# Rescheduling of the second layer's weight and key loads on the sync engine's queue

A Trainium2 kernel in raw Bass, reviewed for correctness before it was run.

## The reference

~~~python
import jax, jax.numpy as jnp
from jax import lax
import numpy as np
D_MODEL = 1024
BATCH = 1
SEQ = 512
DEPTH = 2
DEC_BATCH = 1
DEC_SEQ = 32
PAST_LEN = 256
CHUNK = 64
D_MIX = D_MODEL
D_POOL = D_MIX // 4
POOL_WINDOWS = (2, 4, 8, 16)
POOL_GROUP = D_POOL // len(POOL_WINDOWS)
POOL_HIST = max(POOL_WINDOWS) - 1
D_CONF = (D_MIX - D_POOL) // 2
CONF_WIDTH = 31
D_SC = D_MIX - D_POOL - D_CONF
SC_WIDTH = 3
D_IN = D_POOL + 2 * D_CONF + 3 * D_SC
PEER_HEADS = 8
PEER_NKEYS = 128
PEER_EXPERTS = PEER_NKEYS * PEER_NKEYS
PEER_TOPK = 16
PEER_DKEY = 128
PEER_DHALF = PEER_DKEY // 2
PEER_BLOCK = 128
EPS = 1e-6
kernel_name = 'hybrid_pool_conformer_shortconv_peer_step'
def rms_norm(x, g):
    xf = x.astype(jnp.float32)
    y = xf * lax.rsqrt(jnp.mean(xf * xf, axis=-1, keepdims=True) + EPS)
    return (y * g.astype(jnp.float32)).astype(x.dtype)
def layer_norm(x, g, b):
    xf = x.astype(jnp.float32)
    mu = jnp.mean(xf, axis=-1, keepdims=True)
    var = jnp.mean(jnp.square(xf - mu), axis=-1, keepdims=True)
    y = (xf - mu) * lax.rsqrt(var + EPS)
    return (y * g.astype(jnp.float32) + b.astype(jnp.float32)).astype(x.dtype)
def causal_depthwise(z, hist, w):
    width = w.shape[0]
    zp = jnp.concatenate([hist.astype(z.dtype), z], axis=1)
    y = lax.conv_general_dilated(zp, w[:, None, :].astype(z.dtype), window_strides=(1,), padding='VALID',
                                 dimension_numbers=('NWC', 'WIO', 'NWC'), feature_group_count=z.shape[-1])
    return y, zp[:, zp.shape[1] - (width - 1):]
def pool_mixer(u, hist, start, w_pool, scale):
    bsz, L, _ = u.shape
    up = jnp.concatenate([hist.astype(u.dtype), u], axis=1)
    csp = jnp.pad(jnp.cumsum(up.astype(jnp.float32), axis=1), ((0, 0), (1, 0), (0, 0)))
    pos = jnp.arange(L, dtype=jnp.float32) + start
    off = POOL_HIST + 1
    parts = []
    for g, w in enumerate(POOL_WINDOWS):
        sl = slice(g * POOL_GROUP, (g + 1) * POOL_GROUP)
        s = csp[:, off:off + L, sl] - csp[:, off - w:off - w + L, sl]
        cnt = jnp.minimum(pos + 1.0, float(w))
        parts.append(s / cnt[None, :, None])
    mean = jnp.concatenate(parts, axis=-1)
    d = (mean - u.astype(jnp.float32)).astype(u.dtype).reshape(bsz, L, len(POOL_WINDOWS), POOL_GROUP)
    y = jnp.einsum('blgc,gcd->blgd', d, w_pool).reshape(bsz, L, D_POOL) * scale
    return y, up[:, up.shape[1] - POOL_HIST:]
def mixer(h, hist_pool, hist_dw, hist_sc, start, w_in, w_pool, pool_scale, w_dw, b_dw, ln_g, ln_b, w_sc, w_out):
    p = h @ w_in
    cuts = [D_POOL, D_POOL + D_CONF, D_POOL + 2 * D_CONF, D_POOL + 2 * D_CONF + D_SC, D_POOL + 2 * D_CONF + 2 * D_SC]
    u_pool, c_val, c_gate, s_h, s_b, s_c = jnp.split(p, cuts, axis=-1)
    y_a, nh_pool = pool_mixer(u_pool, hist_pool, start, w_pool, pool_scale)
    z = c_val * jax.nn.sigmoid(c_gate)
    zc, nh_dw = causal_depthwise(z, hist_dw, w_dw)
    y_b = jax.nn.silu(layer_norm(zc + b_dw, ln_g, ln_b))
    ys, nh_sc = causal_depthwise(s_c * s_h, hist_sc, w_sc)
    y_c = s_b * ys
    out = jnp.concatenate([y_a, y_b, y_c], axis=-1) @ w_out
    return out, nh_pool, nh_dw, nh_sc
def peer(h, w_q, sub_keys, expert_u, expert_v):
    bsz, L, D = h.shape
    T = bsz * L
    t = h.reshape(T, D)
    q = (t @ w_q).reshape(T, PEER_HEADS, 2, PEER_DHALF)
    s = jnp.einsum('thpd,hpnd->thpn', q, sub_keys)
    ts, ti = lax.top_k(s, PEER_TOPK)
    cand_s = (ts[:, :, 0, :, None] + ts[:, :, 1, None, :]).reshape(T, PEER_HEADS, PEER_TOPK * PEER_TOPK)
    cand_i = (ti[:, :, 0, :, None] * PEER_NKEYS + ti[:, :, 1, None, :]).reshape(T, PEER_HEADS, PEER_TOPK * PEER_TOPK)
    best_s, best_j = lax.top_k(cand_s, PEER_TOPK)
    ids = jnp.take_along_axis(cand_i, best_j, axis=-1)
    gates = jax.nn.softmax(best_s.astype(jnp.float32), axis=-1).astype(h.dtype)
    blk = min(PEER_BLOCK, T)
    nblk = -(-T // blk)
    pad = nblk * blk - T
    tb = jnp.pad(t, ((0, pad), (0, 0))).reshape(nblk, blk, D)
    ib = jnp.pad(ids, ((0, pad), (0, 0), (0, 0))).reshape(nblk, blk, PEER_HEADS, PEER_TOPK)
    gb = jnp.pad(gates, ((0, pad), (0, 0), (0, 0))).reshape(nblk, blk, PEER_HEADS, PEER_TOPK)
    def expert_block(args):
        xb, idb, gtb = args
        act = jax.nn.gelu(jnp.einsum('td,thkd->thk', xb, expert_u[idb]), approximate=False)
        return jnp.einsum('thk,thkd->td', gtb * act, expert_v[idb])
    out = lax.map(expert_block, (tb, ib, gb)).reshape(nblk * blk, D)[:T]
    return out.reshape(bsz, L, D)
def setup_inputs(seed: int = 0) -> dict:
    key = jax.random.key(seed)
    ks = jax.random.split(key, 24)
    def nrm(k, shape, scale):
        return jax.random.normal(k, shape, jnp.float32) * scale
    return {
        'x_prompt': nrm(ks[0], (BATCH, SEQ, D_MODEL), 1.0),
        'x_sample': nrm(ks[1], (DEC_BATCH, DEC_SEQ, D_MODEL), 1.0),
        'state_pool': nrm(ks[2], (DEPTH, DEC_BATCH, POOL_HIST, D_POOL), 1.0),
        'state_dwconv': nrm(ks[3], (DEPTH, DEC_BATCH, CONF_WIDTH - 1, D_CONF), 0.5),
        'state_shortconv': nrm(ks[4], (DEPTH, DEC_BATCH, SC_WIDTH - 1, D_SC), 1.0),
        'g_mix': 1.0 + nrm(ks[5], (DEPTH, D_MODEL), 0.02),
        'w_in': nrm(ks[6], (DEPTH, D_MODEL, D_IN), D_MODEL ** -0.5),
        'w_pool': nrm(ks[7], (DEPTH, len(POOL_WINDOWS), POOL_GROUP, POOL_GROUP), POOL_GROUP ** -0.5),
        'pool_scale': 1.0 + nrm(ks[8], (DEPTH, D_POOL), 0.02),
        'w_dw': nrm(ks[9], (DEPTH, CONF_WIDTH, D_CONF), CONF_WIDTH ** -0.5),
        'b_dw': nrm(ks[10], (DEPTH, D_CONF), 0.02),
        'ln_g': 1.0 + nrm(ks[11], (DEPTH, D_CONF), 0.02),
        'ln_b': nrm(ks[12], (DEPTH, D_CONF), 0.02),
        'w_sc': nrm(ks[13], (DEPTH, SC_WIDTH, D_SC), SC_WIDTH ** -0.5),
        'w_out': nrm(ks[14], (DEPTH, D_MIX, D_MODEL), D_MIX ** -0.5),
        'g_ffn': 1.0 + nrm(ks[15], (DEPTH, D_MODEL), 0.02),
        'w_q': nrm(ks[16], (DEPTH, D_MODEL, PEER_HEADS * PEER_DKEY), D_MODEL ** -0.5),
        'sub_keys': nrm(ks[17], (DEPTH, PEER_HEADS, 2, PEER_NKEYS, PEER_DHALF), PEER_DHALF ** -0.5),
        'expert_u': nrm(ks[18], (DEPTH, PEER_EXPERTS, D_MODEL), D_MODEL ** -0.5),
        'expert_v': nrm(ks[19], (DEPTH, PEER_EXPERTS, D_MODEL), PEER_HEADS ** -0.5),
        'g_final': 1.0 + nrm(ks[20], (D_MODEL,), 0.02),
    }
def reference(x_prompt, x_sample, state_pool, state_dwconv, state_shortconv, g_mix, w_in, w_pool, pool_scale,
              w_dw, b_dw, ln_g, ln_b, w_sc, w_out, g_ffn, w_q, sub_keys, expert_u, expert_v, g_final):
    xp, xs = x_prompt, x_sample
    bp = x_prompt.shape[0]
    zp_pool = jnp.zeros((bp, POOL_HIST, D_POOL), x_prompt.dtype)
    zp_dw = jnp.zeros((bp, CONF_WIDTH - 1, D_CONF), x_prompt.dtype)
    zp_sc = jnp.zeros((bp, SC_WIDTH - 1, D_SC), x_prompt.dtype)
    pool_p, dw_p, sc_p, pool_s, dw_s, sc_s = [], [], [], [], [], []
    for l in range(DEPTH):
        m, a, b, c = mixer(rms_norm(xp, g_mix[l]), zp_pool, zp_dw, zp_sc, 0, w_in[l], w_pool[l], pool_scale[l],
                           w_dw[l], b_dw[l], ln_g[l], ln_b[l], w_sc[l], w_out[l])
        xp = xp + m
        xp = xp + peer(rms_norm(xp, g_ffn[l]), w_q[l], sub_keys[l], expert_u[l], expert_v[l])
        pool_p.append(a); dw_p.append(b); sc_p.append(c)
        m, a, b, c = mixer(rms_norm(xs, g_mix[l]), state_pool[l], state_dwconv[l], state_shortconv[l], PAST_LEN,
                           w_in[l], w_pool[l], pool_scale[l], w_dw[l], b_dw[l], ln_g[l], ln_b[l], w_sc[l], w_out[l])
        xs = xs + m
        xs = xs + peer(rms_norm(xs, g_ffn[l]), w_q[l], sub_keys[l], expert_u[l], expert_v[l])
        pool_s.append(a); dw_s.append(b); sc_s.append(c)
    y_prompt = rms_norm(xp, g_final)
    y_sample = rms_norm(xs, g_final)
    return (y_prompt, y_sample, jnp.stack(pool_p), jnp.stack(dw_p), jnp.stack(sc_p),
            jnp.stack(pool_s), jnp.stack(dw_s), jnp.stack(sc_s))
_drawn_inputs = setup_inputs
def setup_inputs(seed=0):
    import zlib
    import numpy as np
    out = dict(_drawn_inputs(seed))
    spreads = {}
    factors = {'ln_b': 2.804, 'g_final': 2.953}
    for name, (base, spread) in spreads.items():
        noise = np.random.default_rng([zlib.crc32(name.encode()), seed]).standard_normal(out[name].shape)
        drawn = base * np.exp(spread * noise) if base else spread * noise
        out[name] = __import__('jax').numpy.asarray(drawn.astype(out[name].dtype))
    for name, factor in factors.items():
        out[name] = (out[name] * factor).astype(out[name].dtype)
    return out
~~~

## The kernel before

This version passed the check below.

Parts that the change does not touch are left out, as marked.

~~~python
import math
from contextlib import ExitStack
import concourse.bass as bass
from concourse import mybir
ALU = mybir.AluOpType
ACT = mybir.ActivationFunctionType
AX = mybir.AxisListType
F32 = mybir.dt.float32
U32 = mybir.dt.uint32
I32 = mybir.dt.int32
P = 128
RING = 13
GROUP = 8
TICKS = 42
EPS = 1e-6
LOWEST = -3.0e38
NORM, NORM_ROWS, TURN_X, HT_SET, PROJ_A, PROJ_B, GATE_SIGMOID, HISTORY, GLU = 0, 1, 2, 3, 4, 6, 6, 6, 7
CONV, PROJ_C, KEEP_B, POOLING, TURN_B, POOL_MIX, SH_COPY, POOL_KEEP, SHORT, MEAN, CENTRE = 8, 8, 9, 9, 10, 10, 11, 11, 12, 12, 13
OUT_A, OUT_B, SQUARE, VAR, SCALE, SILU, REPEAT, OUT_C, STATES, X1 = 13, 14, 14, 15, 16, 17, 18, 18, 19, 19
STD2, NORM2, TURN_X1, HT2_SET, QUERY, SCORES, ROUTE, FINISH, LOAD_X = 20, 21, 22, 23, 24, 26, 27, 39, 28
TURN_H = 40
CONV_TICKS = 4
EARLY = {ROUTE + 5: (0, 12), ROUTE + 8: (12, 24)}
TAKEN = 24
ORDER = [(0, 0), (0, 1), (0, 2), (0, 3), (0, 4), (1, 0), (1, 1), (1, 4), (1, 2), (1, 3)]
U_WEIGHT = [0, 5, 5, 6, 7, 7, 7, 7, 1, 1, 1, 1, 2] + [5] * 11 + [7, 7, 0, 0] + [0] * 14
V_WEIGHT = [4, 3, 3, 2, 3, 3, 3, 3, 6, 7, 7, 7, 6] + [2] * 11 + [3, 3, 3, 5] + [5] * 11 + [3, 3, 3]
V_FIRST = [0] * 8 + [11, 17, 12, 12, 8, 5, 5, 3, 3, 3, 8, 3, 3, 3, 3, 3, 11, 11, 4] + [9] * 12 + [0, 0, 1]
V_ALONE = [2, 3, 3, 3, 3, 3, 3, 3, 11, 17, 12, 12, 8, 4, 4, 2, 1, 1, 7, 1, 2, 1, 1, 1, 11, 11, 3] + [10] * 12 + [0, 0, 1]
V_OWN = {0: V_FIRST, 4: V_ALONE, 7: V_ALONE}
U_END = [8, 26, 26, 26, 8, 26, 26, 8, 26, 26]
GELU, WEIGH, TURN = 0, 1, 2
AT_ONCE = {GELU: 0, WEIGH: 0, TURN: 1}
V_PLAN = {0: [(10, 42, 0, 0, 96)], 1: [(0, 25, 0, 96, 128), (29, 42, 1, 0, 56)],
          2: [(0, 25, 1, 56, 128), (29, 42, 2, 0, 56)],
          3: [(0, 25, 2, 56, 84), (25, 35, 2, 84, 128)], 4: [(0, 42, 3, 0, 128)],
          5: [(1, 14, 4, 0, 32), (29, 42, 5, 0, 56)],
          6: [(0, 25, 5, 56, 84), (25, 35, 5, 84, 128)], 7: [(0, 42, 6, 0, 128)],
          8: [(1, 14, 7, 0, 32), (29, 42, 8, 0, 56)], 9: [(0, 25, 8, 56, 128), (29, 42, 9, 0, 48)],
          10: [(0, 42, 9, 48, 128)]}
X_PLAN = [("sum", 0, (1, 10), (1, 27)), ("sum", 1, (2, 10), (2, 27)), ("sum", 2, (3, 10), (3, 36)),
          ("sum", 3, (4, 10), (5, 0)), ("sum", 4, (5, 8), (5, 15)), ("sum", 5, (6, 10), (6, 36)),
          ("sum", 6, (7, 10), (8, 0)), ("sum", 7, (8, 8), (8, 15)), ("norm", 5, (9, 2), (9, 4)),
          ("norm", 6, (9, 8), (9, 10)), ("norm", 7, (9, 14), (9, 16)), ("both", 8, (9, 18), (9, 27)),
          ("both", 9, (10, 20), (11, 0))]
SWITCH, SWITCH_W_IN, SWITCH_W_OUT, SWITCH_W_Q = 3, 9, 19, 27
def build(nc, A, O):
    DEPTH, D = A["g_mix"].shape
    SEQ, LS = A["x_prompt"].shape[1], A["x_sample"].shape[1]
    DP, DC, DSC = A["state_pool"].shape[3], A["state_dwconv"].shape[3], A["state_shortconv"].shape[3]
    HP, HC, HS = A["state_pool"].shape[2], A["state_dwconv"].shape[2], A["state_shortconv"].shape[2]
    NE = A["expert_u"].shape[1]
    HEADS, NK, DH = A["sub_keys"].shape[1], A["sub_keys"].shape[3], A["sub_keys"].shape[4]
    TOPK = 16
    KPICK = HEADS * TOPK
    DC8 = D // P
    CP, CC, CS = DP // P, DC // P, DSC // P
    D_IN = DP + 2 * DC + 3 * DSC
    WINDOWS = (2, 4, 8, 16)
    TILES = SEQ // P + 1
    ITEMS = len(ORDER)
    COPIES = P // LS
    SPICK = KPICK // COPIES
    HALVES = 2 * GROUP
    assert (CP, CC, CS, DC8, KPICK, NK, DH, COPIES, SPICK) == (2, 3, 3, 8, 128, 128, 64, 4, 32)
    assert sorted(ORDER) == [(l, k) for l in range(DEPTH) for k in range(TILES)]
    def layer(m):
        return ORDER[m][0]
    def is_sample(m):
        return ORDER[m][1] == TILES - 1
    def first_tile(m):
        return ORDER[m][1] == 0
    def width(m):
        return LS if is_sample(m) else P
    def loads(m):
        return COPIES if is_sample(m) else 1
    def outputs_state(m):
        return ORDER[m][1] >= TILES - 2
    def state_count(m):
        return sum(outputs_state(i) for i in range(m + 1))
    def samples(m):
        return sum(is_sample(i) for i in range(m + 1))
    def pairs(m):
        return 1 if is_sample(m) else HEADS // 2
    def routed(m, pair):
        return sum(pairs(i) for i in range(m)) + pair + 1
    def queried(m):
        return m + HEADS // 2
    def copied(m, q):
        return 2 * m + 3 + q
    def turned(m, q):
        return 2 * (m - 1) + q + 1
    def above(m):
        return ORDER.index((layer(m) - 1, ORDER[m][1]))
    def share(weight, t0, t1, lo, hi, tick):
        if not t0 <= tick < t1:
            return range(0)
        whole = sum(weight[t0:t1])
        return range(*(lo + math.floor((hi - lo) * sum(weight[t0:t]) / whole + 1e-9) for t in (tick, tick + 1)))
    def picks(n):
        return SPICK if is_sample(n) else KPICK
    def u_at(n, tick):
        return [("u", n, r) for r in share(U_WEIGHT, 0, U_END[n], 0, picks(n), tick)] if 0 <= n < ITEMS else []
    def taken_at(n, tick):
        if n:
            return u_at(n, tick)
        return [("u", 0, r) for r in share(U_WEIGHT, 0, U_END[0], TAKEN, KPICK, tick)]
    def v_at(n, tick):
        weight = V_OWN.get(n, V_WEIGHT)
        return [("v", v, i) for t0, t1, v, lo, hi in V_PLAN.get(n, ()) for i in share(weight, t0, t1, lo, hi, tick)]
    def merged(some, others):
        both = [((i + 0.5) / len(part), p, key) for p, part in enumerate((some, others)) for i, key in enumerate(part)]
        return [key for _, _, key in sorted(both)]
    FETCHES = [key for n in range(ITEMS + 1) for tick in range(TICKS) for key in merged(u_at(n, tick), v_at(n, tick))]
    AT = {key: i for i, key in enumerate(FETCHES)}
    assert len(AT) == sum(picks(v) + width(v) for v in range(ITEMS))
    def landed(engine, key):
        engine.wait_ge(s_row[AT[key] % RING], 16 * (AT[key] // RING + 1))
    def done(engine, key):
        engine.wait_ge(s_free[AT[key] % RING], AT[key] // RING + 1)
    def last_u(n):
        return "u", n, picks(n) - 1
    def last_v(v):
        return "v", v, width(v) - 1
    def place(v, i):
        return (0, i) if is_sample(v) else (i % 4, i // 4)
    GROUPS = [(v, g) for v in range(ITEMS) for g in range(width(v) // GROUP)]
    def groups_at(n, tick):
        after = v_at(n, tick + 1) if tick + 1 < TICKS else v_at(n + 1, 0)
        return [(v, i // GROUP) for _, v, i in after if i % GROUP == 0]
    assert [g for n in range(ITEMS + 1) for tick in range(TICKS) for g in groups_at(n, tick)] == GROUPS
    def ended(n, tick, ago):
        return [n] if n < ITEMS and tick == U_END[n] + (ago if n else AT_ONCE[ago]) else []
    def loads_at(n, tick):
        return [(i, v) for i, (_, v, at, _) in enumerate(X_PLAN) if at == (n, tick)]
    def sums_at(n, tick):
        return [(i, v) for i, (what, v, _, at) in enumerate(X_PLAN) if at == (n, tick) and what != "norm"]
    def norms_at(n, tick):
        return [(i, v) for i, (what, v, _, at) in enumerate(X_PLAN) if at == (n, tick) and what != "sum"]
    SUMS = [v for what, v, _, _ in X_PLAN if what != "norm"]
    NORMS = [v for what, v, _, _ in X_PLAN if what != "sum"]
    assert SUMS == list(range(ITEMS))
    def stored(v):
        return 16 * (X_PLAN.index(next(x for x in X_PLAN if x[0] == "sum" and x[1] == v)) + 1)
    eu = A["expert_u"].rearrange("l e d -> (l e) d")
    ev = A["expert_v"].rearrange("l e d -> (l e) d")
    with ExitStack() as ctx:
        def sb(name, shape, dt=F32):
            return ctx.enter_context(nc.sbuf_tensor(name, shape, dt))
        def ps(name):
            return ctx.enter_context(nc.psum_tensor(name, [P, 1024], F32))
        def sem(name):
            return ctx.enter_context(nc.semaphore(name))
        w_in = sb("w_in_sb", [P, DC8, D_IN])
        w_out = sb("w_out_sb", [P, DC8, D])
        w_q = sb("w_q_sb", [P, DC8, D])
        keys = sb("keys", [P, HEADS, NK])
        rows = sb("rows", [P, RING, D])
        xb = sb("x_mix", [P, D])
# ... lines 160 to 173 left out
        coef = gates
        idf = [gates] + [dots] * (ITEMS - 1)
        best = sb("best", [P, KPICK])
        ident = sb("ident", [P, P])
# ... lines 178 to 187 left out
        x_mid = nc.dram_tensor("x_mid", [SEQ + LS, D], F32).ap()
        keys_1 = nc.dram_tensor("keys_1", [P, HEADS * NK], F32).ap()
        NCH = HC + 1 + 3 + HS + 1
        TAP, BIAS, LNG, LNB, STAP = 0, HC + 1, HC + 2, HC + 3, HC + 4
# ... lines 192 to 227 left out
        TAPS = HC // CONV_TICKS + 1
        def taps_of(tick):
            return range(TAPS * (tick - CONV), min(TAPS * (tick - CONV + 1), HC + 1))
        STATE_CHUNKS = [(ubuf, c, HP) for c in range(CP)] + [(zbuf, c, HC) for c in range(CC)] + \
# ... lines 232 to 251 left out
        s_k1 = sem("second_keys_copied")
        s_k1st = sem("second_keys_stored")
        s_k1ld = sem("second_keys_loaded")
        s_win = [sem(f"w_in_loaded_{j}") for j in range(4)]
        s_wout = sem("w_out_loaded")
        s_wq = sem("w_q_loaded")
        s_pA = sem("first_projection_made")
        s_pBc = sem("second_projection_by_token_copied")
        s_pB = sem("second_projection_turned")
        s_pC = sem("third_projection_made")
        s_mix = sem("x_projected_out")
        s_qry = sem("queries_made")
        s_sc2 = sem("last_scores_made")
        s_hst = sem("states_loaded")
        s_hstT = sem("states_turned")
# ... lines 267 to 282 left out
        s_pd = sem("pool_diff")
        s_ya = sem("pool_mixed")
        s_sh = sem("s_h_copied")
        s_yp = sem("yT_pool_set")
# ... lines 287 to 328 left out
        def x_source(m):
            if layer(m):
                return x_mid[rows_of(m), :]
            if is_sample(m):
                return A["x_sample"][0, :, :]
            return A["x_prompt"][0, m * P:(m + 1) * P, :]
        def x_loads(m):
            return 16 * sum(loads(i) for i in range(m + 1))
        def final_column(v):
            return 4 + 2 * (5, 6, 7, 8, 9).index(v)
        @block.sync
        def _(sp):
            def load_params():
                for l in range(DEPTH):
                    for name, r, n in (("g_mix", 0, DC8), ("g_ffn", DC8, DC8), ("pool_scale", 2 * DC8, CP)):
                        sp.dma_start(rows[r:r + n, 1, l * P:(l + 1) * P],
                                     A[name][l].rearrange("(c p) -> c p", p=P)).then_inc(s_gn, 16)
                for l in range(DEPTH):
                    taps = rows[0:NCH, 0, l * DC:(l + 1) * DC]
                    sp.dma_start(taps[TAP:TAP + HC + 1, :], A["w_dw"][l]).then_inc(s_prm, 16)
                    sp.dma_start(taps[BIAS:BIAS + 1, :], A["b_dw"][l:l + 1, :]).then_inc(s_prm, 16)
                    sp.dma_start(taps[LNG:LNG + 1, :], A["ln_g"][l:l + 1, :]).then_inc(s_prm, 16)
                    sp.dma_start(taps[LNB:LNB + 1, :], A["ln_b"][l:l + 1, :]).then_inc(s_prm, 16)
                    sp.dma_start(taps[STAP:NCH, :], A["w_sc"][l]).then_inc(s_prm, 16)
            def load_w_in(l):
                for j in range(4):
                    sp.dma_start(w_in[:, 2 * j:2 * j + 2, :],
                                 A["w_in"][l, 2 * j * P:(2 * j + 2) * P, :].rearrange("(c p) n -> p c n", p=P))\
                        .then_inc(s_win[j], 16)
            def load_w_out(l):
                sp.dma_start(w_out[:, :, :], A["w_out"][l].rearrange("(c p) n -> p c n", p=P)).then_inc(s_wout, 16)
            def load_w_q(l):
                sp.dma_start(w_q[:, :, :], A["w_q"][l].rearrange("(c p) n -> p c n", p=P)).then_inc(s_wq, 16)
            def load_keys():
                for l in range(DEPTH):
                    sp.dma_start(rows[:, 2 + l, :].rearrange("p (h q d) -> p h q d", h=HEADS, q=2),
                                 A["sub_keys"][l].rearrange("h q n d -> n h q d")).then_inc(s_kld, 16)
            def load_w_pool(l):
                sp.wait_ge(s_wpz, 1)
                for g in range(len(WINDOWS)):
                    r = 64 * (g % 2)
                    sp.dma_start(w_pool[r:r + 64, g // 2, r:r + 64], A["w_pool"][l, g]).then_inc(s_wp, 16)
            def load_x(m):
                if m:
                    sp.wait_ge(s_xst, 16 * m)
                    sp.wait_ge(s_xn2, m)
                    if turned(m - 1, 1):
                        sp.wait_ge(s_qtT, turned(m - 1, 1))
                if layer(m):
                    sp.wait_ge(s_xost, stored(above(m)))
                for q in range(loads(m)):
                    n = width(m)
                    sp.dma_start(xb[q * n:(q + 1) * n, :], x_source(m)).then_inc(s_x, 16)
            def load_states(m):
                l = layer(m)
                sp.wait_ge(s_idsT, m)
                sp.dma_start(upper[0:HP, 0:DP], A["state_pool"][l, 0]).then_inc(s_hst, 16)
                sp.dma_start(upper[0:HC, DP:DP + DC], A["state_dwconv"][l, 0]).then_inc(s_hst, 16)
                sp.dma_start(upper[0:HS, DP + DC:D], A["state_shortconv"][l, 0]).then_inc(s_hst, 16)
            def store_states(m):
                l, o = layer(m), "sample" if is_sample(m) else "prompt"
                sp.wait_ge(s_nsc, state_count(m))
                sp.dma_start(O["new_pool_" + o][l, 0], upper[0:HP, 0:DP]).then_inc(s_nso, 16)
                sp.dma_start(O["new_dwconv_" + o][l, 0], upper[0:HC, DP:DP + DC]).then_inc(s_nso, 16)
                sp.dma_start(O["new_shortconv_" + o][l, 0], upper[0:HS, DP + DC:D]).then_inc(s_nso, 16)
            def mixer(m, tick):
                if tick == 0 and is_sample(m):
                    load_states(m)
                if tick == STD2 and outputs_state(m):
                    store_states(m)
                if tick == X1:
                    sp.wait_ge(s_x1, m + 1)
                    sp.dma_start(x_mid[rows_of(m), :], xb[0:width(m), :]).then_inc(s_xst, 16)
                if tick == LOAD_X and m + 1 < ITEMS:
                    load_x(m + 1)
                if tick == LOAD_X and m == 0:
                    sp.wait_ge(s_k1, 1)
                    sp.dma_start(keys_1, x_out[:, :]).then_inc(s_k1st, 16)
            def edges(n, tick):
                for i, v in loads_at(n, tick):
                    if i:
                        sp.wait_ge(s_xost, 16 * i)
                    else:
                        sp.wait_ge(s_k1st, 16)
                    sp.wait_ge(s_xst, 16 * (v + 1))
                    sp.dma_start(x_out[0:width(v), :], x_mid[rows_of(v), :]).then_inc(s_xo, 16)
                for i, v in sums_at(n, tick):
                    if X_PLAN[i][0] == "sum":
                        sp.wait_ge(s_yend, v + 1)
                        sp.dma_start(x_mid[rows_of(v), :], x_out[0:width(v), :]).then_inc(s_xost, 16)
                for i, v in norms_at(n, tick):
                    sp.wait_ge(s_fin, NORMS.index(v) + 1)
                    k = ORDER[v][1]
                    dst = O["y_sample"][0] if is_sample(v) else O["y_prompt"][0, k * P:(k + 1) * P, :]
                    sp.dma_start(dst, x_out[0:width(v), :]).then_inc(s_xost, 16)
                if n == SWITCH:
                    before = sum(layer(m) == 0 for m in range(ITEMS))
                    if tick == SWITCH_W_IN:
                        sp.wait_ge(s_pC, before)
                        load_w_in(1)
                        sp.wait_ge(s_ya, before)
                        load_w_pool(1)
                    if tick == SWITCH_W_OUT:
                        sp.wait_ge(s_mix, before)
                        load_w_out(1)
                    if tick == SWITCH_W_Q:
                        sp.wait_ge(s_qry, queried(before - 1))
                        load_w_q(1)
                        sp.wait_ge(s_sc2, before)
                        sp.wait_ge(s_k1st, 16)
                        sp.dma_start(keys[:, :, :].rearrange("p h n -> p (h n)"), keys_1).then_inc(s_k1ld, 16)
                if (n, tick) == (ITEMS - 1, 1):
                    sp.wait_ge(s_xst, 16 * ITEMS)
                    sp.wait_ge(s_xn2, ITEMS)
                    sp.wait_ge(s_qtT, turned(ITEMS - 1, 1))
                    sp.dma_start(xb[:, :], A["g_final"].rearrange("(a d) -> a d", a=1).partition_broadcast(P))\
                        .then_inc(s_gfin, 16)
            load_x(0)
            load_params()
            load_keys()
            load_w_pool(0)
            load_w_out(0)
            load_w_q(0)
            for tick in range(TICKS):
                mixer(0, tick)
            for n in range(ITEMS + 2):
                for tick in range(TICKS):
                    edges(n, tick)
                    if n + 1 < ITEMS:
                        mixer(n + 1, tick)
            sp.wait_ge(s_xost, 16 * len(X_PLAN))
            sp.wait_ge(s_nso, 48 * state_count(ITEMS - 1))
            sp.wait_ge(s_xst, 16 * ITEMS)
        @block.gpsimd
        def _(pool):
            nc.gpsimd.memset(w_pool[:, :, :], 0.0).then_inc(s_wpz, 1)
            nc.gpsimd.memset(ident[:, :], 0.0).then_inc(s_const, 1)
            nc.gpsimd.iota(iota_i[:, :], pattern=[[1, TOPK]], base=0, channel_multiplier=0).then_inc(s_const, 1)
            pool.wait_ge(s_const, 2)
            nc.gpsimd.affine_select(out=ident[:, :], in_=ident[:, :], compare_op=ALU.not_equal, fill=1.0,
                                    base=0, pattern=[[-1, P]], channel_multiplier=1).then_inc(s_const, 1)
            for at, (kind, m, i) in enumerate(FETCHES):
                j = at % RING
                if kind == "u":
                    if i % SPICK == 0:
                        pool.wait_ge(s_ids, routed(m, i // SPICK))
                    table, index = eu, ids[:, i:i + 1]
                else:
                    if i == 0:
                        pool.wait_ge(s_idsT, m + 1)
                    a, b = place(m, i)
                    table, index = ev, idsT[:, m % 2, LS * a + b:LS * a + b + 1]
                if at == RING - 1:
                    pool.wait_ge(s_sc2, 1)
                if at >= RING:
                    pool.wait_ge(s_free[j], at // RING)
                nc.gpsimd.indirect_dma_start(out=rows[:, j, :], out_offset=None, in_=table[:, :],
                                             in_offset=bass.IndirectOffsetOnAxis(ap=index, axis=0))\
                    .then_inc(s_row[j], 16)
        @block.scalar
        def _(act):
            steps = [0]
            def step(ins):
                ins.then_inc(act_step, 1)
                steps[0] += 1
            def settle():
                act.wait_ge(act_step, steps[0])
            def rms_std(src, junk, out, n, done):
                step(nc.scalar.activation(junk, src, ACT.Square, accum_out=stat[0:n, out:out + 1]))
                settle()
                nc.scalar.activation(stat[0:n, out + 1:out + 2], stat[0:n, out:out + 1], ACT.Sqrt,
                                     bias=eps[0:n, :], scale=1.0 / D).then_inc(done, 1)
            def norm_rows(m, col, inverted, done):
                act.wait_ge(inverted, m + 1)
                if m and col == 0:
                    act.wait_ge(s_h, m)
                nc.scalar.activation(xn, xb[:, :], ACT.Copy, scale=stat[:, col + 1:col + 2]).then_inc(done, 1)
            def keep_keys():
                act.wait_ge(s_ktT, 1)
                nc.scalar.copy(keys[:, :, :].rearrange("p h n -> p (h n)"), acc[:, :]).then_inc(s_kset, 1)
                nc.scalar.copy(x_out[:, :], psH[:, :]).then_inc(s_k1, 1)
            def mixer(m, tick):
                l = layer(m)
                L = width(m)
                if tick == NORM:
                    act.wait_ge(s_x, x_loads(m))
                    if m:
                        act.wait_ge(s_idsT, m)
                    rms_std(xb[:, :], psA[:, :], 0, P, s_std1)
                if tick == NORM_ROWS:
                    norm_rows(m, 0, s_inv1, s_xn)
                if tick == PROJ_A + 1 and m:
                    act.wait_ge(s_pAt, m)
                    nc.scalar.copy(upper, psB[:, :]).then_inc(s_pAc, 1)
                if tick == GATE_SIGMOID:
                    act.wait_ge(s_pA, m + 1)
                    nc.scalar.activation(sig[:, :, 0:L], p_gate[:, :, 0:L], ACT.Sigmoid).then_inc(s_sig, 1)
                if tick == KEEP_B and m:
                    act.wait_ge(s_pC, m + 1)
                    nc.scalar.copy(hT[:, :, :], tri(psA[:, :])).then_inc(s_pBc, 1)
                if tick == (SH_COPY if m else KEEP_B):
                    if m:
                        act.wait_ge(s_pB, m)
                    else:
                        act.wait_ge(s_pC, 1)
                    nc.scalar.copy(shc[:, :, 0:L], p_sh[:, :, 0:L]).then_inc(s_sh, 1)
                if tick == POOL_KEEP:
                    act.wait_ge(s_ya, m + 1)
                    for c in range(CP):
                        step(nc.scalar.activation(yT[:, c, 0:L], p_ya[:, c, 0:L], ACT.Copy,
# ... lines 539 to 560 left out
                if tick == SCORES:
                    act.wait_ge(s_qry, queried(m))
                    if outputs_state(m):
                        act.wait_ge(s_nso, 48 * state_count(m))
# ... lines 565 to 583 left out
            def lay_out(v, g):
                k = GROUPS.index((v, g))
                act.wait_ge(s_cT, v + 1)
                if k >= 2:
                    u, before = GROUPS[k - 2]
                    done(act, ("v", u, GROUP * (before + 1) - 1))
                dst, src = laid[:, k % 2 * GROUP:(k % 2 + 1) * GROUP], coefT[:, v % 2, :]
                if is_sample(v):
# ... lines 592 to 611 left out
            def first_queries():
                for pair in range(HEADS // 2):
                    act.wait_ge(s_qry, pair + 1)
                    nc.scalar.copy(qT0[:, 2 * pair:2 * pair + 2, :], q0[pair])\
                        .then_inc(s_qT, 1)
# ... lines 617 to 628 left out
            mixer(0, FINISH)
            for n in range(ITEMS + 2):
                for tick in range(TICKS):
                    for v in ended(n, tick, GELU):
# ... lines 633 to 635 left out
                    for i, v in norms_at(n, tick):
                        final_std(i, v)
                    if n + 1 < ITEMS:
                        mixer(n + 1, tick)
                    for v, g in groups_at(n, tick):
                        lay_out(v, g)
        @block.tensor
        def _(pe):
# ... lines 644 to 674 left out
            def project_out(m, c, start, stop):
                pe.wait_ge(s_wout, 16 * (layer(m) + 1))
                for half in (0, 512):
                    last = nc.tensor.matmul(psA[:, half:half + 512], yT[:, c, :], w_out[:, c, half:half + 512],
                                            start=start, stop=stop)
                if stop:
                    last.then_inc(s_mix, 1)
            def project(m, dst, first, k):
                pe.wait_ge(s_win[k // 2], 16 * (layer(m) + 1))
                for c in range(DC8):
                    o = first + c * P
# ... lines 686 to 688 left out
            def mixer(m, tick):
                l = layer(m)
                L = width(m)
                if tick == NORM:
# ... lines 693 to 706 left out
                if tick in (PROJ_A, PROJ_A + 1):
# ... lines 708 to 714 left out
                    if tick == PROJ_A + 1:
# ... lines 716 to 718 left out
                        for c in range(DC8):
                            last = turn(psB[:, c * P:(c + 1) * P], upper[:, c * P:(c + 1) * P])
                        last.then_inc(s_pA, 1)
                if m == 0 and tick in (PROJ_B, PROJ_B + 1):
                    for k in range(4 * (tick - PROJ_B), 4 * (tick - PROJ_B) + 4):
# ... lines 724 to 731 left out
                if tick == PROJ_C:
                    pe.wait_ge(s_z, m + 1)
                    for k in range(DC8):
                        last = nc.tensor.matmul(p_sc2[:, 0, 0:L], w_in[:, k, 2 * D:D_IN], hT[:, k, 0:L],
                                                start=k == 0, stop=k == DC8 - 1)
                    last.then_inc(s_pC, 1)
                if tick == TURN_B and m:
                    pe.wait_ge(s_pBc, m)
# ... lines 740 to 743 left out
                if tick == POOL_MIX:
                    pe.wait_ge(s_wp, 16 * (l + 1) * len(WINDOWS))
                    pe.wait_ge(s_pd, m + 1)
                    for c in range(CP):
                        last = nc.tensor.matmul(p_ya[:, c, 0:L], w_pool[:, c, :], pdif[:, c, 0:L],
                                                start=True, stop=True)
                    last.then_inc(s_ya, 1)
                if tick == MEAN:
                    pe.wait_ge(s_yp, m + 1)
# ... lines 753 to 796 left out
                if tick in (QUERY, QUERY + 1):
# ... lines 798 to 806 left out
                    if tick == QUERY + 1:
                        last.then_inc(s_qry, 1)
                if tick == SCORES:
                    if l == 0:
                        pe.wait_ge(s_kset, 1)
                    else:
                        pe.wait_ge(s_k1ld, 16)
                    for q in range(2):
                        yield
# ... lines 816 to 818 left out
                        last.then_inc(s_qtT, 1)
                    for q, dst, made in ((0, psB, s_sc), (1, psA, s_sc2)):
                        yield
                        pe.wait_ge(s_qT, copied(m, q))
                        for h in range(4 * q, 4 * q + 4):
                            for half in range(2):
                                r = slice(half * DH, (half + 1) * DH)
                                to, t, o = dst, slice(0, P), 512 * half + NK * (h % 4)
                                if is_sample(m):
                                    to, t, o = psB, slice(h // 2 * LS, (h // 2 + 1) * LS), 512 * half + NK * (h % 2)
                                last = nc.tensor.matmul(to[t, o:o + NK], qT[r, h, t], keys[r, h, :],
                                                        start=True, stop=True)
                        last.then_inc(made, 1)
# ... lines 832 to 860 left out
            def first_projection():
                pe.wait_ge(s_hT, 1)
                for k in range(DC8):
                    pe.wait_ge(s_win[k // 2], 16)
                    for c in range(CP, DC8):
                        last = nc.tensor.matmul(psB[:, c * P:(c + 1) * P], w_in[:, k, c * P:(c + 1) * P], hT[:, k, :],
                                                start=k == 0 and c in (CP, 4), stop=k == DC8 - 1,
                                                skip_group_check=True)
                last.then_inc(s_pA, 1)
                taps()
                pe.wait_ge(s_gnS, 1)
# ... lines 872 to 881 left out
            def first_queries():
                pe.wait_ge(s_hT2, 1)
                pe.wait_ge(s_wq, 16)
                def queries(pair):
                    for k in range(DC8):
                        for h in (2 * pair, 2 * pair + 1):
                            last = nc.tensor.matmul(q0[pair][:, h % 2, :], w_q[:, k, h * P:(h + 1) * P], hT[:, k, :],
                                                    start=k == 0 and h % 2 == 0, stop=k == DC8 - 1,
                                                    skip_group_check=True)
                    last.then_inc(s_qry, 1)
                def scores(pair):
                    for h in (2 * pair, 2 * pair + 1):
                        for half in range(2):
                            r = slice(half * DH, (half + 1) * DH)
                            last = nc.tensor.matmul(scores0(pair, h % 2, half), qT0[r, h, :], keys[r, h, :], start=True, stop=True)
                    return last
                queries(0)
# ... lines 899 to 909 left out
                scores(2)
                scores(3).then_inc(s_sc2, 1)
            params()
            pe.wait_ge(s_ones, 1)
# ... lines 914 to 935 left out
            for _ in mixer(0, FINISH):
                pass
            for n in range(ITEMS + 1):
                for tick in range(TICKS):
                    for v in ended(n, tick, TURN):
                        turn_coefficients(v)
                    if tick == TURN_H and n + 1 < ITEMS:
                        turn_h(n + 1)
                    tokens = v_at(n, tick)
                    some = 2 if u_at(n, tick) else 4
                    if n + 1 < ITEMS:
                        for _ in mixer(n + 1, tick):
                            if tokens:
# ... lines 949 to 953 left out
        def _(dve):
# ... lines 955 to 997 left out
            def taps(m, some):
                l, L = layer(m), width(m)
                chunks = CC if m else CC - 1
                for k in some:
# ... lines 1002 to 1021 left out
            def pool_windows(m):
                L = width(m)
                E = HP + L
# ... lines 1025 to 1050 left out
            def short_conv(m):
                l, L = layer(m), width(m)
                dve.wait_ge(s_sh, m + 1)
                dve.wait_ge(s_pC, m + 1)
                step(nc.vector.tensor_tensor(mbuf[:, 0:2, HS:HS + L], p_sc01[:, :, 0:L], shc[:, 0:2, 0:L], ALU.mult))
                dve.wait_ge(s_yp, m + 1)
# ... lines 1057 to 1096 left out
            def top_keys(m, pair):
# ... lines 1098 to 1102 left out
                elif m == 0:
                    dve.wait_ge(s_sc2, 1)
                elif pair == 0:
                    dve.wait_ge(s_sc, m + 2)
                    dve.wait_ge(s_sc2, m + 1)
                yield from top16([(src[:, o:o + NK] if m else scores0(pair, h, half), tv[:, h, half, :], ti[:, h, half, :])
                                  for h, half in some for o in (512 * half + NK * (2 * (pair % 2) + h),)])
# ... lines 1110 to 1119 left out
            def experts(m, pair):
# ... lines 1121 to 1146 left out
                chain(nc.vector.tensor_scalar(ids[:, o:o + SPICK], idf[m][:, o:o + SPICK],
                                              float(layer(m) * NE), None, ALU.add))
                dve.sem_inc(s_ids, 1)
            def logits(m):
# ... lines 1151 to 1156 left out
            def turned_ids(m):
                if m >= 2:
                    done(dve, last_v(m - 2))
                dve.wait_ge(s_iT, m + 1)
                chain(nc.vector.tensor_scalar(idsT[:, m % 2, 0:width(m)], psA[:, 0:width(m)], float(layer(m) * NE),
                                              None, ALU.add))
                dve.sem_inc(s_idsT, 1)
# ... lines 1164 to 1174 left out
            def mixer(m, tick):
                l, L = layer(m), width(m)
                if tick == NORM_ROWS:
                    dve.wait_ge(s_std1, m + 1)
# ... lines 1179 to 1191 left out
                if tick == HISTORY:
                    if m:
                        yield from histories(m)
                        dve.wait_ge(s_pA, m + 1)
                    else:
                        dve.wait_ge(s_u0, 1)
# ... lines 1198 to 1241 left out
                if tick == X1:
                    dve.wait_ge(s_mix, m + 1)
                    nc.vector.tensor_tensor(xb[:, :], psA[:, :], xb[:, :], ALU.add).then_inc(s_x1, 1)
                if tick == NORM2:
# ... lines 1246 to 1297 left out
            for tick in range(CENTRE, TICKS):
                for _ in mixer(0, tick):
                    pass
                for r in range(*EARLY.get(tick, (0, 0))):
                    take_row(0, r)
            for n in range(ITEMS + 2):
                for tick in range(TICKS):
                    for i, v in sums_at(n, tick):
# ... lines 1306 to 1310 left out
                    picked = taken_at(n, tick)
                    if n + 1 < ITEMS:
                        for _ in mixer(n + 1, tick):
                            if picked:
# ... lines 1315 to 1317 left out
_INS = ['x_prompt', 'x_sample', 'state_pool', 'state_dwconv', 'state_shortconv', 'g_mix', 'w_in', 'w_pool',
        'pool_scale', 'w_dw', 'b_dw', 'ln_g', 'ln_b', 'w_sc', 'w_out', 'g_ffn', 'w_q', 'sub_keys', 'expert_u',
        'expert_v', 'g_final']
_OUTS = ['y_prompt', 'y_sample', 'new_pool_prompt', 'new_dwconv_prompt', 'new_shortconv_prompt',
         'new_pool_sample', 'new_dwconv_sample', 'new_shortconv_sample']
def kernel(**inputs):
# ... lines 1324 to 1329 left out
    for name in _INS:
        a = _np.ascontiguousarray(inputs[name])
        arrays[f"in_{name}"] = a
        ins[name] = nc.dram_tensor(f"in_{name}", a.shape, _mybir.dt.from_np(a.dtype), kind="ExternalInput").ap()
# ... lines 1334 to 1339 left out
    for name, s in zip(_OUTS, out_shapes):
        outs[name] = nc.dram_tensor(f"out_{name}", tuple(s), _mybir.dt.float32, kind="ExternalOutput").ap()
# ... lines 1342 to 1345 left out
~~~

## The change

The kernel holds one layer's `w_in`, `w_out`, `w_q` and `keys` in SBUF and replaces them with the second layer's once the first layer's five items are done with them. The change gives each switch its own (item, tick) point. `w_in` and `w_pool` stay where they were, while `w_out`, `w_q` and the keys move into the following item. Two added waits, on `s_pA` and `s_pC`, hold these large loads back until the first second-layer item has made its early projections. Row fetches and the `w_in` load then share the DMA engines with less other traffic.

~~~diff
--- before.py
+++ after.py
@@ -42,9 +42,9 @@
           ("sum", 3, (4, 10), (5, 0)), ("sum", 4, (5, 8), (5, 15)), ("sum", 5, (6, 10), (6, 36)),
           ("sum", 6, (7, 10), (8, 0)), ("sum", 7, (8, 8), (8, 15)), ("norm", 5, (9, 2), (9, 4)),
           ("norm", 6, (9, 8), (9, 10)), ("norm", 7, (9, 14), (9, 16)), ("both", 8, (9, 18), (9, 27)),
           ("both", 9, (10, 20), (11, 0))]
-SWITCH, SWITCH_W_IN, SWITCH_W_OUT, SWITCH_W_Q = 3, 9, 19, 27
+SWITCH_W_IN, SWITCH_W_OUT, SWITCH_W_Q = (3, 9), (4, 7), (4, 9)
 def build(nc, A, O):
     DEPTH, D = A["g_mix"].shape
     SEQ, LS = A["x_prompt"].shape[1], A["x_sample"].shape[1]
     DP, DC, DSC = A["state_pool"].shape[3], A["state_dwconv"].shape[3], A["state_shortconv"].shape[3]
@@ -420,24 +420,25 @@
                     sp.wait_ge(s_fin, NORMS.index(v) + 1)
                     k = ORDER[v][1]
                     dst = O["y_sample"][0] if is_sample(v) else O["y_prompt"][0, k * P:(k + 1) * P, :]
                     sp.dma_start(dst, x_out[0:width(v), :]).then_inc(s_xost, 16)
-                if n == SWITCH:
-                    before = sum(layer(m) == 0 for m in range(ITEMS))
-                    if tick == SWITCH_W_IN:
-                        sp.wait_ge(s_pC, before)
-                        load_w_in(1)
-                        sp.wait_ge(s_ya, before)
-                        load_w_pool(1)
-                    if tick == SWITCH_W_OUT:
-                        sp.wait_ge(s_mix, before)
-                        load_w_out(1)
-                    if tick == SWITCH_W_Q:
-                        sp.wait_ge(s_qry, queried(before - 1))
-                        load_w_q(1)
-                        sp.wait_ge(s_sc2, before)
-                        sp.wait_ge(s_k1st, 16)
-                        sp.dma_start(keys[:, :, :].rearrange("p h n -> p (h n)"), keys_1).then_inc(s_k1ld, 16)
+                before = sum(layer(m) == 0 for m in range(ITEMS))
+                if (n, tick) == SWITCH_W_IN:
+                    sp.wait_ge(s_pC, before)
+                    load_w_in(1)
+                    sp.wait_ge(s_ya, before)
+                    load_w_pool(1)
+                if (n, tick) == SWITCH_W_OUT:
+                    sp.wait_ge(s_mix, before)
+                    sp.wait_ge(s_pA, before + 1)
+                    load_w_out(1)
+                if (n, tick) == SWITCH_W_Q:
+                    sp.wait_ge(s_qry, queried(before - 1))
+                    sp.wait_ge(s_pC, before + 1)
+                    load_w_q(1)
+                    sp.wait_ge(s_sc2, before)
+                    sp.wait_ge(s_k1st, 16)
+                    sp.dma_start(keys[:, :, :].rearrange("p h n -> p (h n)"), keys_1).then_inc(s_k1ld, 16)
                 if (n, tick) == (ITEMS - 1, 1):
                     sp.wait_ge(s_xst, 16 * ITEMS)
                     sp.wait_ge(s_xn2, ITEMS)
                     sp.wait_ge(s_qtT, turned(ITEMS - 1, 1))
~~~

## The check

The check is the build for the chip, then a run in the instruction-level simulator with its race detector on. The run must end, and the outputs must be finite and agree with the reference within bounds. The ways it can end:

A. it passes
B. a data race: two accesses to the same memory (SBUF, PSUM or DRAM) that nothing orders, a PSUM bank conflict among them
C. a semaphore race: a wait that different increments can meet, or an increment or clear that is not ordered with a wait and can change what the wait sees
D. deadlock or hang: instructions wait on each other for ever, whether the build finds the cycle, the simulator stops, or the run times out
E. NaN or inf turns up in an output or on the way
F. wrong values: finite, but they differ from the reference by more than the check allows
G. a read of memory that was never written or still holds another tile's data, or an access out of bounds
H. the build refuses the kernel: no space, an operand or instruction that the hardware rules do not allow, or a check of the builder such as low-precision accumulation
I. the chip stops the program with an error

## The review, before the run

`before` is 5: items 0 to 4 are layer 0. Item 5, the first of layer 1, runs as `mixer(5, tick)` at n = 4. The loads move from (3,19) and (3,27) to (4,7) and (4,9).

**Overwriting layer-0 weights.** All three layer-0 guards are kept.
- `w_out` still waits `s_mix >= 5`, raised by item 4's last `project_out`.
- `w_q` still waits `s_qry >= queried(4) = 8`: four increments from `first_queries`, then one per item.
- `keys` still waits `s_sc2 >= 5` and `s_k1st >= 16`.

Item 4 is the last reader of each buffer, and item 5 reaches QUERY only at tick 24. Safe.

**Readers of the new data.** `project_out` waits `s_wout >= 16 * (layer(m) + 1)`, which is 32, from OUT_A, tick 13. SCORES waits `s_k1ld >= 16`, tick 26. The QUERY wait on `s_wq` is not shown. At the new place no other visible wait orders that DMA before the query matmuls. Moving the load does not move any PE wait.

**Deadlock, the main new risk.** SP now blocks at (4,7) on `s_pA >= 6` and at (4,9) on `s_pC >= 6`.
- Counts: `s_pA` rises once per item, in `first_projection` for item 0 and at PROJ_A + 1 afterwards. The sigmoid's wait `s_pA, m + 1` confirms it, so 6 means item 5 at (4,5). `s_pC` rises once per item at PROJ_C, so 6 means (4,8).
- Inputs of those projections from SP: `w_in` is issued at (3,9) and `load_x(5)` at (3,28), both earlier in SP's queue.
- `load_x(5)` needs `s_xost >= stored(0) = 16`, from the store at (1,27).
- `s_pC` needs `s_z`, hence GLU, the sigmoid and `s_pA`. None of these needs `w_out`, `w_q` or `keys`.
- Interleaved PE tokens at n = 4 belong to v = 3 and need fetched rows and coefficients and, before the first, item 2's sum. Item 2's sum at (3,36) uses `x_out`, loaded at (3,10).
- SP's next edge work after the switches is the `x_out` load at (4,10), used only by the sum at (5,0).
- Item 5 is not a sample, so there is no `load_states` at (4,0). Item 4's state stores are issued at (3,20).

No cycle found. PE's first need of a delayed load is tick 13, after both increments.

**Ordering lost by moving the waits.** `load_x(5)` at (3,28) used to follow SP's waits on `s_mix`, `s_qry` and `s_sc2`; now it does not. It overwrites `xb`, so this deserves the least trust. Its own waits are `s_xst >= 80`, `s_xn2 >= 5` and `s_qtT >= turned(4,1) = 8`. They cover the x1 store, the second normalisation and the PE's transposes from `xb`. `load_x(8)`, after the other sample item 7, already ran with only these kinds of waits, and so did items 2 to 4. The x_mid store at (3,19) is covered by `s_x1`, which itself follows `s_mix`. The sum store at (3,36) is covered by `s_yend`. The first `x_out` load already waited `s_k1st`.

**PSUM.** Item 5's junk write to `psA` is guarded by `act.wait_ge(s_idsT, m)`, not by SP's old waits. No PSUM access moves.

**Semaphores.** `s_pA` and `s_pC` are incremented by PE alone, in program order. `s_wout`, `s_wq` and `s_k1ld` keep one increment per load, with no clears.

**Python.** Tuple comparison with `(n, tick)` is correct and each point occurs once. `SWITCH` is removed; its only visible use was the replaced block. A use in an omitted line would break the build, but nothing suggests one.

**Shapes and numerics.** Transfers, layouts and arithmetic are unchanged.

Chances: A 93%, B 2%, C 1%, D 2%, E 0.3%, F 0.5%, G 0.4%, H 0.6%, I 0.2%.

Forecast: A

## The result

The version passed the check. It also gave the right result on a Trainium2 chip.

## Which parts matter

Each of these was run through the same check:

- the change without its part at lines 46 to 46 (from `SWITCH, SWITCH_W_IN, SWITCH_W_OUT, SWITCH_W_Q = 3, 9, 19, 27`) of the kernel before: deadlocked ("DeadlockException: Deadlock detected! / simulate(): machine quiescent with 51 timeline(s) still parked — deadlock: /   core 0 I-12350: parked on DeviceAcquire { device: Engine { engine: PE, component: WAIT_STAGE }, role: OTHER, parts: DeviceParts { mask: 65535, mode: 0 } }")

## Why

The change moves three loads later in the sync engine's queue and adds two waits. It holds because every new wait is met by work that does not need the loads behind it, and because the old guards on the overwritten buffers moved along with the loads.

**Overwrites.** Items 0 to 4 are layer 0, so `before` is 5.
- `w_out` waits for `s_mix` at 5, the last `project_out` of item 4.
- `w_q` waits for `queried(4)`, which is 8: four increments from `first_queries` and one each from items 1 to 4.
- `keys` waits for `s_sc2` at 5 and for `s_k1st`.

In the tensor engine's code order, item 4's reads of all three buffers (at n = 3) also stand before item 5's increments of `s_pA` and `s_pC`, so the added waits come after those reads too; whether a lower target in the old guards would fail was not run.

**The wait on `s_pA`.** In sync's code order, `load_w_in(1)` is at (3, 9), `load_x(5)` at (3, 28) and `sp.wait_ge(s_pA, before + 1)` at (4, 7). The sixth increment is item 5's, at tick 5. It needs `w_in` and `xb`, both issued before the wait, and not `w_out`.

**The wait on `s_pC`.** The sixth increment comes at item 5's PROJ_C, tick 8. It depends on `s_z`, and through that on the gate and `s_pA`. It needs neither `w_q` nor `keys`.

**How late the loads may stand.** Within a tick `edges` runs before `mixer`.
- At (4, 19) sync waits for item 5's `s_x1`. That needs `s_mix` and so the new `w_out`. Moving `load_w_out(1)` to (4, 20) would put it behind that wait and deadlock (not run).
- At (4, 28) `load_x(6)` waits for `s_qtT` at `turned(5, 1)`, which is 10. That needs item 5's queries and so the new `w_q`.

The points (4, 7) and (4, 9) are well before both.

**Lost ordering.** `load_x(5)` no longer follows the moved waits. Its own waits, `s_xst` at 80, `s_xn2` at 5, `s_qtT` at 8 and `s_xost` at 16, remain. The race detector found nothing.

**The run with a part left out.** With the old constants, `SWITCH_W_IN` is 9 and `(n, tick) == SWITCH_W_IN` compares a tuple with an integer. It is false on every trip, and Python raises nothing. The other two tests fail alike, so none of the second layer's loads in this block is issued.

In code order the holder would be `load_w_in(1)` on sync at (3, 9). The waiter is the tensor engine in item 5's projection, at n = 4, in its wait on `s_win[k // 2]`. It needs 32 and the semaphore stays at 16. The tool reports "machine quiescent with 51 timeline(s) still parked" and names PE; that this wait is the first to stick is inferred.

**Not settled.** No run drops the two added waits, so nothing shows that correctness needs them. The layer-0 guards alone cover the overwrites. No timings are given, so any gain in speed is open. The tensor engine's wait on `s_wq` before layer-1 queries is inferred from the clean race check.

## On a chip

The version gave the right result on a Trainium2 chip, so little about correctness is left open. Whether the later loads help speed is not shown; the Trainium skill's page "DMA: Bandwidth & Descriptors" says that DMAs from all issuing engines share the same 16 DMA engines and interleave, so the gain would have to be measured.

## The review in hindsight

The review forecast A and was right. The deciding step was the deadlock trace. It counted the sixth increments of `s_pA` and `s_pC` to item 5 at (4,5) and (4,8). It then listed what those projections need from sync (`w_in` at (3,9), `load_x(5)` at (3,28)) and found both earlier in the queue. "PE's first need of a delayed load is tick 13, after both increments" closed the cycle question.

It also found the less obvious effect: `load_x(5)` had lost its place behind the moved waits. It checked the three remaining waits that protect `xb`, and named the fourth, on `s_xost`, in the deadlock trace.

One thin spot: it found the placement safe without asking how late it could have been. Sync's own wait on `s_x1` at (4,19) sets the limit for `w_out`, and the wait on `s_qtT` in `load_x(6)` at (4,28) sets it for `w_q`.

The line "Tuple comparison with `(n, tick)` is correct" was right. The run with the old constants shows how much rests on it: with integers in those names all the switch loads vanish silently.

## What to carry to other kernels

When a load moves later in an in-order queue and gains a wait, list what the awaited increment needs from that same queue and check that all of it is issued earlier. Then find the next wait in the queue that depends on the load itself, directly or through other engines; the load must stand before it.

When schedule constants change shape, check every comparison against them. A tuple compared with an integer is simply false, and in the run above the instructions guarded that way were never issued and the kernel deadlocked.
